# A change to a kernel

A Trainium2 kernel in Tile. Each change is traced through the code before it is run; then its result is given, and at the end why.

## The inputs

From the reference program:

~~~python
D_MODEL = 2048
BATCH = 1
SEQ = 256
DEPTH = 1
GRID_W = 64
GM_GROUPS = 8
GM_HEAD = 128
GM_WIDTH = GM_GROUPS * GM_HEAD
CHUNK = 128
NA_HEADS = 16
NA_HEAD_DIM = 64
NA_WIDTH = NA_HEADS * NA_HEAD_DIM
NA_KR = 8
NA_KC = 16
N_BRANCH = 2
IN_COLS = 2 * GM_WIDTH + 3 * NA_WIDTH + N_BRANCH * D_MODEL
D_FF = 5504
CONV_W = 3
RMS_EPS = 1e-6
LN_EPS = 1e-5
NEG_INF = -1e30
kernel_name = "hybrid_gmlp_natten_convffn_encoder"
_drawn_inputs = setup_inputs
def setup_inputs(seed: int = 0) -> dict:
    key = jax.random.key(seed)
    ks = jax.random.split(key, 17)
    f32 = jnp.float32
    n = lambda k, s: jax.random.normal(k, s, f32)
    return {
        "x": n(ks[0], (BATCH, SEQ, D_MODEL)),
        "norm_mix": 1.0 + 0.1 * n(ks[1], (DEPTH, D_MODEL)),
        "w_in": n(ks[2], (DEPTH, D_MODEL, IN_COLS)) * D_MODEL ** -0.5,
        "gm_ln_g": 1.0 + 0.1 * n(ks[3], (DEPTH, GM_WIDTH)),
        "gm_ln_b": 0.01 * n(ks[4], (DEPTH, GM_WIDTH)),
        "gm_w_s": n(ks[5], (DEPTH, GM_GROUPS, CHUNK, CHUNK)) * CHUNK ** -0.5,
        "gm_b_s": 1.0 + 0.1 * n(ks[6], (DEPTH, GM_GROUPS, CHUNK)),
        "na_rpb": 0.5 * n(ks[7], (DEPTH, NA_HEADS, 2 * NA_KR - 1, 2 * NA_KC - 1)),
        "w_branch": n(ks[8], (DEPTH, GM_WIDTH + NA_WIDTH, D_MODEL)) * GM_WIDTH ** -0.5,
        "w_out": n(ks[9], (DEPTH, D_MODEL, D_MODEL)) * D_MODEL ** -0.5,
        "norm_ffn": 1.0 + 0.1 * n(ks[10], (DEPTH, D_MODEL)),
        "w_up": n(ks[11], (DEPTH, D_MODEL, 2 * D_FF)) * D_MODEL ** -0.5,
        "conv_k": n(ks[12], (DEPTH, CONV_W, 2 * D_FF)) * CONV_W ** -0.5,
        "conv_b": 0.01 * n(ks[13], (DEPTH, 2 * D_FF)),
        "w_down": n(ks[14], (DEPTH, D_FF, D_MODEL)) * D_FF ** -0.5,
        "norm_final": 1.0 + 0.1 * n(ks[15], (D_MODEL,)),
    }
def setup_inputs(seed=0):
    import zlib
    import numpy as np
    out = dict(_drawn_inputs(seed))
    spreads = {}
    factors = {'gm_ln_b': 8.0, 'conv_b': 8.0}
    for name, (base, spread) in spreads.items():
        noise = np.random.default_rng([zlib.crc32(name.encode()), seed]).standard_normal(out[name].shape)
        drawn = base * np.exp(spread * noise) if base else spread * noise
        out[name] = __import__('jax').numpy.asarray(drawn.astype(out[name].dtype))
    for name, factor in factors.items():
        out[name] = (out[name] * factor).astype(out[name].dtype)
    return out
~~~

## The kernel

This version passes the check below. Parts that the changes do not touch are left out, as marked.

~~~python
from contextlib import ExitStack
import concourse.bass as bass
import concourse.tile as tile
from concourse import mybir
from concourse._compat import with_exitstack
from concourse.masks import make_identity
F32 = mybir.dt.float32
BF16 = mybir.dt.bfloat16
F32R = mybir.dt.float32r
AF = mybir.ActivationFunctionType
OP = mybir.AluOpType
AX = mybir.AxisListType
PSUM = bass.MemoryType.PSUM
T = 256
D = 2048
NT = T // 128
KD = D // 128
GMW = 1024
GMG = 8
HEADS = 16
NAW = 1024
DFF = 5504
NF = DFF // 128
IN_COLS = 2 * GMW + 3 * NAW + 2 * D
U0, V0, Q0, K0, VA0, GA0, GB0 = 0, 1024, 2048, 3072, 4096, 5120, 7168
RPB_R, RPB_C = 15, 31
NEG = -1e30
ROWS = T // 64
NBLK = 4
WIN = 32
WIN0 = (0, 8, 24, 32)
HPG = 4
RUN = (ROWS - 1) * RPB_C + WIN
RMS_EPS = 1e-6
LN_EPS = 1e-5
LOAD_AHEAD = 5
SPLIT_AHEAD = 3
WAKE = 9
V_QUADS, V_ORDER = ((5,), (0, 1, 6, 7, 8, 9, 10, 11, 12, 13, 2, 3, 4, 5, 14, 15))
VA_QUADS, VA_ORDER = ((2, 4, 6), (6, 7, 0, 1, 2, 3, 10, 11, 4, 5, 14, 15, 12, 13, 8, 9))
X_TURN = ((0, 0), (3, 1), (4, 2), (5, 3), (1, 4), (2, 5), (6, 6), (7, 9))
SPLIT_TO = (2, 4, 4, 7, 8, 8, 11, 12, 12)
STATS_AT, NORM_AT, LN_AT, LATE_AT, ATTN_AT = ((7, 8, 10, 11, 13, 14, 15, 16), 17, 31, 33, 2)
LOAD_ROWS, LOAD_WS, LOAD_LN, LOAD_LATE = ((8, 11, 14, 17), 30, (24, 26, 28), 20)
GELU_AT = (21, 18)
X_SUMS = ((1, 5, 6), (2, 12, 13), (6, 18, 19))
GATE_KEPT, GATE_MADE = (1, 2, 6), (0, 3, 4)
GATE_QUADS = ((0, 1, 2, 4, 5, 6),) * 2
GATE_ORDER = ((2, 3, 0, 1, 4, 5, 10, 11, 12, 13, 6, 7, 8, 9, 14, 15), (8, 9, 6, 7, 12, 13, 14, 15, 2, 3, 0, 1, 4, 5, 10, 11))
GATE_SPLIT = ({0: (2, 4, 3), 3: (1, 2, 1)}, {3: (2, 2, 2), 0: (4, 2, 1)})
GATE_TILES = (0, 1, 2, 0, 1, 2, 2, 1, 0)
GATE_FIRST = (40, (44, 46, 48, 48), (49, 51))
GATE_JOB = (3, (6, 6, 7, 7), (9, 12))
# ... lines 54 to 66 stand in the diff
DOWN_PAIRS = (3, 5, 6, 7, 9, 10, 11, 13, 14, 15, 17, 18, 19)
DOWN_QUADS = (DOWN_PAIRS, (2, 4, 5, 6, 8, 9, 10, 12, 13, 14, 16, 17, 18))
DOWN_SPLIT = (6, 10, 14, 18)
DOWN_JOBS = ((1, 3), (5, 7), (9, 11), (13, 17))
FIN_AT = 36
@with_exitstack
def trunk_kernel(ctx, tc, x, x_t, vecs, w_in, ln_g, ln_b, w_st, b_s, rpb, w_branch, w_out, w_up, w_down,
                 norm_final, out):
    nc = tc.nc
    ctx.enter_context(tc.manual_schedule())
    def pool(name, side="left", bufs=1, space=None):
        kw = {} if space is None else {"space": space}
        st = ExitStack()
        p = st.enter_context(tc.tile_pool(name=name, bufs=bufs, side=side, reuse_waits="tile", **kw))
        return p, st
    def keep(name, side="left", bufs=1, space=None):
        p, st = pool(name, side, bufs, space)
        ctx.push(st)
        return p
    psum = keep("psum", bufs=8, space=PSUM)
    const = keep("const")
    wpool = keep("weights")
    tmp = keep("tmp")
    hpool = keep("hT")
    turns, turns_st = pool("turns")
    turns = {"p": turns}
    ypool, y_st = pool("yT", "right")
    junk = tmp.tile([128, 512], F32, name="junk")
    def bank():
        return psum.tile([128, 512], F32, name="bank")
    pieces = []
    def plan(src, row0, nk, blocks):
        first = len(pieces)
        for k in range(0, nk, 2):
            pieces.append((src, row0 + k * 128, min(2, nk - k), blocks, 128 * src.shape[-1]))
        return first
    def plan_wide(src, row0, order, c0):
        first = len(pieces)
        for k in order:
            pieces.append((src, row0 + k * 128, 2, (c0, 512, 1, 0), 512))
        return first
    raw, split_t = {}, {}
    whole, units, halved = {}, {}, set()
    n_loaded = [0]
    n_split = [0]
    def load_to(n):
        while n_loaded[0] < min(n, len(pieces)):
            i = n_loaded[0]
            n_loaded[0] += 1
            if i in preload:
                for f in preload[i]:
                    f()
            src, r0, kn, (c0, cn, nb, cs), step = pieces[i]
            if i in halved:
                kn = 1
            w = wpool.tile([128, 2, 512], F32, name="wraw", bufs=LOAD_AHEAD)
            ld = src.shape[-1]
            if i == 0:
                for k in range(kn):
                    nc.sync.dma_start(w[:, k, :cn], src[r0:r0 + 128, c0 + k * step:c0 + k * step + cn])
            elif nb == 1:
                nc.sync.dma_start(
                    w[:, :kn, :cn],
                    bass.AP(tensor=src.tensor, offset=src.offset + r0 * ld + c0,
                            ap=[[ld, 128], [step, kn], [1, cn]]))
            else:
                for b in range(nb):
                    nc.sync.dma_start(
                        w[:, :kn, b * cn:(b + 1) * cn],
                        bass.AP(tensor=src.tensor, offset=src.offset + r0 * ld + c0 + b * cs,
                                ap=[[ld, 128], [step, kn], [1, cn]]))
            raw[i] = w
            if i in whole:
                whole[i] = w
    def split_to(n):
        while n_split[0] < min(n, len(pieces)):
            i = n_split[0]
            n_split[0] += 1
            src, r0, kn, (c0, cn, nb, cs), step = pieces[i]
            w = raw.pop(i)
            h = wpool.tile([128, 2, 512], F32R, name="whi", bufs=SPLIT_AHEAD + 1)
# ... lines 148 to 187 left out
    def spread_products(g, ps, i, h, l):
        kind, n0, nk, m, acts, done = g
        k0 = 2 * (i - n0)
        def high(k):
            for b, p in enumerate(ps):
                nc.tensor.matmul(p, h[:, k - k0, b * 128:(b + 1) * 128], acts(k), start=k == 0, stop=k == nk - 1)
        def low(k):
            for b, p in enumerate(ps):
# ... lines 196 to 221 left out
    def run_group(g, by_block=0):
# ... lines 223 to 226 left out
        for i in range(n0, n1 - by_block):
# ... lines 228 to 231 left out
            if kind == "ws":
                spread_products(g, ps, i, h, l)
                continue
# ... lines 235 to 245 left out
    def wide(src, row0, order, c0, acts, quads, room, done, sums=None, stored=None, split=None, late=False, lead=4, behind=()):
        n0 = plan_wide(src, row0, order, c0)
        boxes = {}
        for q in quads:
# ... lines 250 to 259 left out
            if ready:
# ... lines 261 to 263 left out
                continue
# ... lines 265 to 271 left out
    def sum_acts_at(i, j, box, pair, room, name, early=False):
        at(i, lambda: act_sums(pair(), box, room, early))
# ... lines 274 to 295 left out
    def turned_sums(q, box):
        f, w = mg["f", q], out_sums_room("f", F32)
# ... lines 298 to 331 left out
    def run_wide(g, tail=0):
# ... lines 333 to 348 left out
        for i in range(n0, n1 - tail):
# ... lines 350 to 357 left out
            if q not in quads:
# ... lines 359 to 361 left out
                continue
            st, sp = q == quads[0], q == quads[-1]
            k, k1 = order[2 * q:2 * q + 2]
            if r == 0:
# ... lines 366 to 373 left out
                continue
# ... lines 375 to 597 left out
    at_pool = {}
    def ev_va_sums(P, i):
        def go():
            va = at_pool["va"] = [first_room(n, F32) for n in ("t13", "t24")]
            at_pool["va4"] = [[v[:, c] for c in range(2)] for v in va]
            post_sums(P, at_pool["va4"], junk)
        at(i + 1, go)
    def ev_va(ps, i):
        add_sums(ps, at_pool["va4"])
        va = at_pool["va"]
# ... lines 608 to 610 left out
        def windows(r):
            for b in range(NBLK):
                c0 = (r % 2) * 64 + WIN0[b]
                nc.gpsimd.dma_start(at_pool["v"][r * WIN:(r + 1) * WIN, b, :],
# ... lines 615 to 623 left out
    def ev_qk(j):
        def done(ps, i):
            a = turns["p"].tile([128, 4, T], F32, name="tk")
            for n, p in enumerate(ps):
                nc.scalar.activation(a[:, n], p[:, T:], AF.Copy)
                nc.vector.tensor_add(a[:, n], p[:, :T], a[:, n])
            def spread():
                rb = st1["rb"]
                q = at_pool["p"].tile([128, 2, T], F32, name="qp")
# ... lines 633 to 636 left out
                at_pool["qk", j] = (q, a)
# ... lines 638 to 640 left out
    def bias_start(i, g):
        A = at_pool["p"]
# ... lines 643 to 652 left out
        def keep_window(b):
            t, half = divmod(b, 2)
            own = slice(half * 64, (half + 1) * 64)
            bias = at_pool["bias", g][own, t]
# ... lines 657 to 673 left out
        def mask(t):
            if t == 0:
                at_pool["bias", g] = A.tile([128, NT, HPG, 128], F32, name="bias")
# ... lines 677 to 682 left out
    def attend(j, i):
        A = at_pool["p"]
        box = {}
        last = HEADS // 4 - 1
        def scores():
            q, a = at_pool.pop(("qk", j))
# ... lines 689 to 700 left out
            bias = at_pool["bias", j].rearrange("p t (s m) n -> p s t (m n)", s=2)
# ... lines 702 to 729 left out
        def apply():
            pT = box["pT"]
            pp = bank()
            for m in range(2):
                for b in range(NBLK):
                    for s in range(2):
                        h, q = 4 * j + 2 * m + s, (b % 2) * 64
                        nc.tensor.matmul(pp[s * 64:(s + 1) * 64, m * T + b * 64:m * T + (b + 1) * 64],
                                         at_pool["v"][:, b, h * 64:(h + 1) * 64],
                                         pT[:, 4 * s + 2 * (b // 2) + m, q:q + 64],
                                         start=True, stop=True, skip_group_check=True)
            at_pool["done"] = at_pool.get("done", 0) + 2
            for m in range(2):
                y, v = yT[GMG + 2 * j + m], packed(pp[:, m * T:(m + 1) * T])
                nc.scalar.activation(in_blocks(y[:, 0, :]), v, AF.Copy)
                nc.vector.tensor_sub(in_blocks(y[:, 1, :]), v, in_blocks(y[:, 0, :]).bitcast(F32))
        def point():
            if j > 1:
                at_pool["apply", j - 2]()
            if j:
                at_pool["turn", j - 1]()
            scores()
        def behind():
            at_pool["apply", j - 1]()
            turn()
        at_pool["turn", j], at_pool["apply", j] = turn, apply
        at(i, point)
        for n in range(2):
            at(i + 1 + n, lambda n=n: soft(range(4 * n, 4 * n + 4)))
            at(i + 4 + n, lambda n=n: weigh(range(4 * n, 4 * n + 4)))
        if j == last:
            at(i + 7, behind)
            at(i + 11, apply)
    mg = {}
    def gate_tile(br):
        mg["t", br] = mg["p"].tile([128, NT, 1024], F32, name=f"g{br}")
    def ev_gate(br, j):
        def done(ps, i):
            if j == 0:
                gate_tile(br)
            g = mg[br, j] = mg["t", br][:, :, j * 512:(j + 1) * 512]
            for t in range(NT):
                nc.scalar.activation(g[:, t, :], ps[t], AF.Sigmoid, scale=st1["r"][:, t:t + 1])
        return done
    def ev_gate_sums(br):
        def done(P, i):
            def go():
                gate_tile(br)
                mg["x", br] = [[mg["t", br][:, t, c * 512:(c + 1) * 512] for c in range(2)] for t in range(NT)]
                post_sums(P, mg["x", br], junk)
            at(i + 1, go)
        return done
    def ev_gate_wide(br):
        def done(ps, i):
            g = mg["t", br]
            add_sums(ps, mg["x", br])
            def sigmoid():
                for t in range(NT):
                    nc.scalar.activation(g[:, t, :], g[:, t, :], AF.Sigmoid, scale=st1["r"][:, t:t + 1])
            at(i + 1, sigmoid)
            for c in range(2):
                mg[br, 2 + c] = g[:, :, c * 512:(c + 1) * 512]
        return done
    def ev_branch(br, j):
        def done(ps, i):
            g = mg[br, j]
            for t in range(NT):
                nc.vector.tensor_mul(g[:, t, :], ps[t], g[:, t, :])
            if br == 1:
                both = [g[:, t, :] for t in range(NT)]
                if j == 1:
                    both = [room_f(2 + t) for t in range(NT)]
                mg["both", j] = both
                for t in range(NT):
                    nc.vector.tensor_add(both[t], g[:, t, :], mg[0, j][:, t, :])
                at(i + 1 if j == 3 else g_m2[0][1] + TURN_LATE if j == 1 else i + 2, lambda: turn_m(j))
        return done
    def open_m(half):
        p, mg["m_st", half] = pool(f"mT{half}")
        for c in range(half * 4, half * 4 + 4):
            mg["mT"] += new_pair(p, f"m{c}")
            mg["pairs"].append(pair_of[p, f"m{c}"])
# ... lines 812 to 818 stand in the diff
        ps = [bank() for _ in range(2)]
        for k2, p in enumerate(ps):
            for kk in range(2):
                c = k2 * 2 + kk
                for t in range(NT):
                    nc.tensor.transpose(p[:, kk * T + t * 128:kk * T + (t + 1) * 128],
                                        g[t][:, c * 128:(c + 1) * 128], ident)
        for k2, p in enumerate(ps):
            k = j * 4 + k2 * 2
            if k // 2 in OUT_PAIRS:
                nc.scalar.activation(room_f(k // 2), p, AF.Copy)
            split_pair(p, mg["mT"][k:k + 2], None)
    rs = {}
    def ev_sums(j, room):
        def done(P, i):
            x2 = rs["x2"]
            p1, p5, p6, p7 = P
            x11, x12, x21, x22 = (x2[:, t, c * 512:(c + 1) * 512] for t in range(2) for c in (j, j + 1))
            m = {}
            def first_half():
                ab, cd = room("t13", F32), room("t24", F32)
                m["v"], m["u3"], m["w"] = cd[:, 0], cd[:, 1], ab[:, 0]
                nc.scalar.activation(ab[:, 0], p1, AF.Copy)
                nc.vector.tensor_add(x11, p1, x11)
                nc.vector.tensor_sub(ab[:, 1], ab[:, 0], p6)
                nc.vector.tensor_add(m["v"], p5, ab[:, 1])
                nc.vector.tensor_add(m["u3"], p7, ab[:, 1])
                nc.vector.tensor_add(m["w"], p5, m["u3"])
            def second_half():
                nc.vector.tensor_sub(x12, x12, m["v"])
                nc.vector.tensor_add(x21, x21, m["u3"])
                nc.vector.tensor_sub(x22, x22, m["w"])
            at(i + 1, first_half)
            at(i + 2, second_half)
        return done
    def load_residual(j):
        nc.gpsimd.dma_start(rs["x2"][:, :, j * 512:(j + 1) * 512],
                            bass.AP(tensor=x.tensor, offset=x.offset + j * 512,
                                    ap=[[D, 128], [128 * D, NT], [1, 512]]))
    def ev_out(g):
        def done(ps, i):
            x2 = rs["x2"]
            for t in range(NT):
                for c in range(2):
                    v = x2[:, t, (2 * g + c) * 512:(2 * g + c + 1) * 512]
                    nc.vector.tensor_add(v, ps[t][c], v)
            def squares(j):
                for t in range(NT):
                    nc.scalar.activation(junk, x2[:, t, j * 512:(j + 1) * 512], AF.Square,
                                         accum_out=rs["ss"][:, t, j:j + 1])
            for c in range(2):
                at(i + TURN_X2[g] + c, lambda j=2 * g + c: turn_x2(j))
                at(i + 3 + c, lambda j=2 * g + c: squares(j))
            if g == 1:
                at(i + 5, norm2)
        return done
    def norm2():
        s = const.tile([128, NT], F32, name="ss2")
        nc.vector.tensor_reduce(s, rs["ss"], axis=AX.X, op=OP.add)
        r = rstd("n2", s, D, RMS_EPS)
        at(cur[0] + 3, lambda: rs.__setitem__("rb", bcast_cols(r)))
    def turn_x2(j):
        x2 = rs["x2"]
        for k2 in range(2):
            p = bank()
            for kk in range(2):
                c = j * 4 + k2 * 2 + kk
                for t in range(NT):
                    nc.tensor.transpose(p[:, kk * T + t * 128:kk * T + (t + 1) * 128],
                                        x2[:, t, c * 128:(c + 1) * 128], ident)
            k = j * 4 + k2 * 2
            rs["h", k], rs["h", k + 1] = new_pair(hpool, f"h{k // 2}")
            split_pair(p, (rs["h", k], rs["h", k + 1]), gffn[:, k:k + 2])
    ff = {}
    def ev_up(f0, nb):
        def done(ps, i):
            n = nb
            a = []
            own = {}
            for p in ps:
# ... lines 899 to 943 left out
        nc.scalar.activation(junk, columns_of(t, j) if v is None else v, AF.Square, accum_out=fin["ss"][:, t, j:j + 1])
# ... lines 945 to 1021 left out
    w_br, w_o, w_u, w_d = w_branch[0], w_out[0], w_up[0], w_down[0]
# ... lines 1023 to 1037 left out
    for n, (q, i, j) in enumerate(X_SUMS):
        sum_acts_at(i, j, first_sums[2 * q], lambda q=q: q,
                    lambda name, dt, i=i: first_room("s2" if name == "f" and i < 16 else name, dt), f"s{n}", True)
    g_u = [stationary(w_in2, 0, KD, U0 + j * 512, 512, 1, 0, xt, ev_u(j)) for j in range(2)]
    def g_qk(j):
        return stationary(w_in2, 0, KD, Q0 + j * 256, 256, 2, K0 - Q0, xt, ev_qk(j))
    def g_gate(br, j):
        return natural(w_in2, 0, KD, (GA0, GB0)[br] + j * 512, 512, xt, ev_gate(br, j))
    def g_branch(br, j):
        return natural(w_br, br * 1024, 8, j * 512, 512, lambda k: yT[br * 8 + k], ev_branch(br, j))
    g_at = [g_qk(0), g_gate(0, 0), g_qk(1), g_gate(1, 0), g_qk(2), g_gate(0, 1), g_qk(3), g_gate(1, 1),
            g_branch(0, 0), g_branch(0, 1)]
    g_m = [g_branch(1, 0), g_branch(1, 1)]
    m_sums = {2 * q: {} for q in OUT_PAIRS}
    g_kept, x_kept = {}, {}
    gate_turn, gate_held = [0], {}
    def split_read(kept, g, tile_of, queue=nc.gpsimd):
        def read(pair, box, n):
            u = box.setdefault("u", [])
            u.append([tile_of(pair, p + n) for p in "hl"])
            for t, src in zip(u[-1], kept[pair, g][n]):
                queue.dma_start(t.bitcast(F32), src)
            if len(u) == 2:
                split_sums(box, u)
        return read
    def kept_sums(pair, box):
        held = [s for p, s in gate_held.values() if p == pair]
        if held:
            box["s"] = held[0]
            return
        n = GATE_TILES[gate_turn[0]]
        gate_turn[0] += 1
        o = sums_room(f"s{n}", F32R)
        nc.sync.dma_start(o.bitcast(F32), x_kept[pair])
        box["s"] = sums_of(o)
        gate_held[n] = pair, box["s"]
    g_gw = [wide(w_in2, 0, GATE_ORDER[br], (GA0, GB0)[br] + 1024, xt, GATE_QUADS[br], sums_room,
                 (ev_gate_sums(br), ev_gate_wide(br)), stored=kept_sums, lead=(2, 4)[br], behind=((), (0,))[br],
                 split=(GATE_SPLIT[br], split_read(g_kept, br, lambda pair, name: sums_room("k" + name, F32R), nc.sync)))
            for br in range(2)]
    g_m2 = [g_branch(br, j) for j in (2, 3) for br in range(2)]
    out_room = {n: f"h{m}" for m, n in enumerate(("s0", "s1", "s2", "s3", "h13", "l13", "h24", "l24"))}
    def out_sums_room(name, dt):
        if name in ("s0", "s1", "s2", "s3"):
            return hpool.tile([128, 2, 512], dt, name=out_room[name])
        return sums_room("l24" if name == "f" else name, dt)
    def split_ahead(src, kept, room, high, queue, pair, g, c0, load_at, adds, splits, later, raw=None, last=False):
        box = {}
        def load():
            w = box["w"] = (at_pool[raw] if raw else room()).tile([128, 4, 512], F32, name="tw")
            ld = src.shape[-1]
            queue.dma_start(w, bass.AP(tensor=src.tensor, offset=src.offset + pair * 256 * ld + c0,
                                           ap=[[ld, 128], [128 * ld, 2], [1, 1024]]))
        def add(d, a, b):
            w = box["w"]
            nc.vector.tensor_add(w[:, d], w[:, a], w[:, b])
        def split(c):
            w = box["w"][:, c:c + 2]
            h = box[c] = room().tile([128, 2, 512], F32R, name=high(c))
            nc.scalar.activation(h, w, AF.Copy)
            nc.vector.tensor_sub(w.bitcast(F32R), w, h.bitcast(F32))
        def write(c, n):
            for dst, v in zip(kept[pair, g][n], (box[c].bitcast(F32), box["w"][:, c:c + 2])):
                queue.dma_start(dst, v)
        at(load_at, load)
        for i, (d, a, b) in zip(adds, ((0, 0, 1), (1, 1, 3), (3, 0, 3), (2, 2, 3))):
            if last:
                at(i - 1, lambda i=i, d=d, a=a, b=b: at(i, lambda: add(d, a, b)))
            else:
                at(i, lambda d=d, a=a, b=b: add(d, a, b))
        for i, c, name in zip(splits, (0, 2), ("13", "24")):
            at(i, lambda c=c: split(c))
            at(i + later, lambda c=c, name=name: write(c, name))
    def split_rows(name, pair, g):
        return {m: [dram.tile([128, 2, 512], F32, name=f"{name}_{h}{m}_{pair}_{g}") for h in "hl"]
                for m in ("13", "24")}
    def out_split_tile(pair, name):
        if pair == OUT_SET:
            return hpool.tile([128, 2, 512], F32R, name=out_room[name])
        return rs["twice"].tile([128, 2, 512], F32R, name=name)
    t_kept = {}
# ... lines 1119 to 1126 stand in the diff
    for n, (pair, br) in enumerate((pair, br) for br in range(2) for pair in GATE_SPLIT[br]):
        g_kept[pair, br] = split_rows("gate", pair, br)
        i, (a, b, c) = (g_at[2 * n][1], GATE_JOB) if n else (0, GATE_FIRST)
        split_ahead(w_in2, g_kept, lambda: at_pool["jobs"],
                    lambda c: f"th{c}", nc.sync, pair, br, (GA0, GB0)[br] + 1024, i + a, [i + k for k in b],
                    [i + k for k in c], 3, "jobs2" if n else "jobs")
    def keep_sums(q):
        nc.gpsimd.dma_start(x_kept[q], first_sums[2 * q]["tile"].bitcast(F32))
    for n, q in enumerate(GATE_KEPT):
        at(KEEP_AT[n], lambda q=q: keep_sums(q))
    for q in GATE_KEPT + GATE_MADE:
        x_kept[q] = dram.tile([128, 2, 512], F32, name=f"xsums{q}")
    def sums_job(q, i, j, tiles):
        box = {}
        def sums():
            w, box["o"] = tiles()
            box["w"], a = w, x_pairs[q]
            f = w[:, 0].rearrange("p (k t) -> p k t", k=2)
            nc.vector.tensor_add(f, a[:, :, 0, :].bitcast(F32), a[:, :, 1, :].bitcast(F32))
            act_blocks(w[:, 1], *(f[:, k, t * 128:(t + 1) * 128] for k in range(2) for t in range(2)))
        def split():
            w, o = box["w"], box["o"]
            nc.scalar.activation(o[:, 0], w[:, 1], AF.Copy)
            nc.vector.tensor_sub(o[:, 1], w[:, 1], o[:, 0].bitcast(F32))
        at(i, sums)
        at(j, split)
        at(j + 2, lambda: nc.gpsimd.dma_start(x_kept[q], box["o"].bitcast(F32)))
    def in_y(names):
        return [ypool.tile([128, 2, 512], dt, name=n) for n, dt in zip(names, (F32, F32R))]
    def in_jobs():
        t = at_pool["jobs2"].tile([128, 4, 512], F32, name="tw")
        return t[:, :2], t[:, 2:].bitcast(F32R)
    for q, i, j, w, o in GATE_SUMS:
        sums_job(q, i, j, lambda w=w, o=o: in_y((w, o)))
    sums_job(GATE_MADE[-1], g_at[8][1] + GATE_LATE, g_at[8][1] + GATE_LATE + 1, in_jobs)
    for n, q in enumerate(OUT_PAIRS):
        i = g_m2[0][1] + OUT_SUMS[n]
        at(i, lambda n=n, q=q: turned_sums(q, m_sums[2 * q]))
        at(i + 1, lambda n=n, q=q: act_sums_split(m_sums[2 * q], out_sums_room, f"s{n}"))
    g_up = []
    for f in range(0, NF, 2):
        nb = min(2, NF - f)
        g_up.append(stationary(w_u, 0, KD, f * 128, nb * 128, 2, DFF, lambda k: rs["h", k], ev_up(f, nb)))
    h_room = {n: f"h{i}" for i, n in enumerate(("t13", "t24", "h13", "h24", "l13", "l24", "s0", "s1"))}
    def down_room(name, dt):
        return hpool.tile([128, 2, 512], dt, name=h_room[name])
    def stored(pair, box):
        n = ff["turn"] = (ff.get("turn", -1) + 1) % 3
        o = ff["twice"].tile([128, 2, 512], F32R, name="s2") if n == 2 else down_room(f"s{n}", F32R)
        nc.gpsimd.dma_start(o.bitcast(F32), ff["kept"][pair])
        box["s"] = sums_of(o)
    def down_split_tile(pair, name):
        return ff["twice"].tile([128, 2, 512], F32R, name=name)
    d_kept = {}
    def down_order(g):
        free = [p for p in range(NF // 2) if p not in DOWN_PAIRS]
        kept = list(DOWN_PAIRS)
        pairs = [(kept if q in DOWN_QUADS[g] else free).pop(0) for q in range(NF // 2)]
        return tuple(2 * p + kk for p in pairs for kk in range(2)) + (NF - 1,)
    g_dn = [wide(w_d, 0, down_order(g), g * 1024, lambda k: ff["a"][k], DOWN_QUADS[g], down_room,
                 (ev_sums(2 * g, down_room), ev_down if g == 0 else finish), stored=stored,
                 split=({p: (6, 6) for p in DOWN_SPLIT}, split_read(d_kept, g, down_split_tile))) for g in range(2)]
    ff["kept"] = {p: dram.tile([128, 2, 512], F32, name=f"sums{p}") for p in DOWN_PAIRS}
    for p, turn in zip(DOWN_SPLIT, DOWN_JOBS):
        for g in range(2):
            d_kept[p, g] = split_rows("down", p, g)
            i = g_up[turn[g]][1]
            split_ahead(w_d, d_kept, lambda: ff["more"], lambda c: "so", nc.gpsimd, p, g, g * 1024, i, range(i + 6, i + 10), (i + 10, i + 12), 0)
    first_chunk = X_TURN[1][0]
    preload[2] = [lambda: load_xt(2 * first_chunk, 1)]
    preload[3] = [lambda: load_xt(2 * first_chunk + 1, 1)]
    for n, (c, _) in enumerate(X_TURN[2:]):
        preload.setdefault(n + 4, []).append(lambda c=c: load_xt(2 * c, 2))
    for n, i in enumerate(LOAD_ROWS):
        preload.setdefault(i, []).append(lambda n=n: load_x(512 * n, 512))
    at(0, lambda: x_split(0))
    at(0, lambda: split_to(1))
    at(1, lambda: x_split(2 * first_chunk))
    at(1, lambda: split_to(3))
    at(1, lambda: x_split(2 * first_chunk + 1))
    for c, i in X_TURN[2:]:
        at(i, lambda c=c: x_chunk(c))
    def x_stats(c, t):
        nc.scalar.activation(junk, xs[:, t, c * 512:(c + 1) * 512], AF.Square, accum_out=xsq[:, t, c:c + 1])
    for n, i in enumerate(STATS_AT):
        at(i, lambda n=n: x_stats(*divmod(n, 2)))
# ... lines 1213 to 1221 left out
    for n, (dst, src) in enumerate(((gm_pool["g"], ln_g), (gm_pool["b"], ln_b),
# ... lines 1223 to 1226 left out
    def open_attn():
        xin_st.close()
        A, at_pool["st"] = pool("attn")
        at_pool["p"] = A
        at_pool["v"] = A.tile([128, NBLK, NAW], F32, name="vw")
        bias_start(g_u[1][1] + 2, 0)
        at_pool["jobs"], at_pool["jobs_st"] = pool("jobs")
# ... lines 1234 to 1238 left out
    run_group(g_at[0])
    G_st.close()
    at_pool["jobs2"], jobs2_st = pool("jobs2")
    mg["p"], mg_st = pool("merge", "right")
    mg["fp"], f_st = pool("turned", "right")
    for g in g_at[1:]:
        run_group(g)
    run_group(g_m[0])
    assert at_pool["done"] == HEADS // 2
    jobs2_st.close()
    at_pool["jobs_st"].close()
    at_pool["st"].close()
# ... lines 1251 to 1278 left out
    for half in (1, 0):
        mg["m_st", half].close()
# ... lines 1281 to 1320 left out
def kernel(**inputs):
# ... lines 1322 to 1339 left out
    for i, (shape, dtype) in enumerate(_OUTS):
# ... lines 1341 to 1347 left out
~~~

## The check

Each version is built for the chip and then run in the instruction-level simulator with its race detector on. The run must end, and the outputs must be finite and agree with the reference within bounds. A version can fail by a data race, a semaphore race, a deadlock, NaN or inf, wrong values, a read of memory that it has not written, or a refusal by the build. The simulator fills memory that was never written with NaN and refuses most reads of bytes that still belong to an earlier tile. Tile gives a tile its slot at its first write; tiles of one tag take their slots in the order in which the code first writes them, while other ready work may be reordered; a deadlock over slots is found when the kernel is built.

## Change 1, to the kernel above

~~~diff
--- before.py
+++ after.py
@@ -54,13 +54,14 @@
 GATE_SUMS = ((0, 38, 40, "y4", "y5"), (3, 39, 40, "y6", "y7"))
 GATE_LATE, Y_LATE, TURN_LATE = 7, 44, 2
 KEEP_AT = (22, 25, 29)
-OUT_PAIRS = (0, 1, 2, 3, 4)
-OUT_SUMS = (1, 3, 6, 9, 13)
-OUT_QUADS = ((1, 2, 3, 4, 5),) * 2
-OUT_ORDER = ((10, 11, 0, 1, 6, 7, 2, 3, 8, 9, 4, 5, 12, 13, 14, 15),) * 2
+OUT_PAIRS = (0, 1, 2, 3, 4, 5)
+OUT_SUMS = (1, 3, 6, 9, 13, 14)
+OUT_QUADS = ((1, 2, 3, 4, 5), (1, 2, 3, 4, 5, 6))
+OUT_ORDER = ((10, 11, 0, 1, 6, 7, 2, 3, 8, 9, 4, 5, 12, 13, 14, 15), (12, 13, 10, 11, 0, 1, 6, 7, 2, 3, 8, 9, 4, 5, 14, 15))
 OUT_SET = 3
 OUT_JOB = (10, (15, 15, 15, 15), (17, 20))
-OUT_SPLIT = ({3: (16, 14), 4: (5, 5)}, {3: (12, 10), 4: (12, 10)})
+OUT_SPLIT = ({3: (16, 14), 4: (5, 5)}, {5: (8, 7), 3: (10, 9), 4: (6, 5)})
+OUT_THIRD = (5, 1), 8, (10, 10, 11, 11), (12, 13)
 TURN_X2 = (13, 1)
 Y_GAP = 224
 PAD = 16
@@ -812,7 +813,7 @@
     mg["mT"], mg["pairs"] = [], []
     def room_f(q):
         if ("f", q) not in mg:
-            mg["f", q] = mg["fp"].tile([128, 512], F32, name=f"f{q}")
+            mg["f", q] = mg["fp"].tile([128, 512], F32, name=f"f{q % 5}")
         return mg["f", q]
     def turn_m(j):
         g = mg["both", j]
@@ -1119,8 +1120,15 @@
     g_o = [wide(w_o, 0, OUT_ORDER[g], g * 1024, lambda k: mg["mT"][k], OUT_QUADS[g], sums_room,
                 (ev_sums(2 * g, sums_room), ev_out(g)), m_sums, split=(OUT_SPLIT[g], split_read(t_kept, g, out_split_tile)), late=g == 0) for g in range(2)]
     dram = keep("dram", space=bass.MemoryType.DRAM)
-    for n, (pair, g) in enumerate((pair, g) for g in range(2) for pair in OUT_SPLIT[g]):
+    third, load_third, add_third, split_third = OUT_THIRD
+    out_jobs = [(pair, g) for g in range(2) for pair in OUT_SPLIT[g] if (pair, g) != third]
+    for n, (pair, g) in enumerate([*out_jobs, third]):
         t_kept[pair, g] = split_rows("out", pair, g)
+        if (pair, g) == third:
+            i = g_at[0][1]
+            split_ahead(w_o, t_kept, lambda: at_pool["jobs"], lambda c: f"th{c}", nc.gpsimd, pair, g, g * 1024, i + load_third,
+                        [i + a for a in add_third], [i + a for a in split_third], 0, raw="jobs2")
+            continue
         i = g_at[2 * n][1]
         split_ahead(w_o, t_kept, lambda: at_pool["jobs"], lambda c: f"th{c}", nc.sync, pair, g, g * 1024, i + OUT_JOB[0], [i + a for a in OUT_JOB[1]],
                     [i + a for a in OUT_JOB[2]], 4, last=True)
~~~

### Trace

1. The hunks in order.
- Constants: `OUT_PAIRS` gains 5 and `OUT_SUMS` gains 14. For g=1, `OUT_QUADS` becomes 1..6, `OUT_ORDER` starts with 12, 13 and `OUT_SPLIT` gains pair 5. `OUT_THIRD` is new.
- `room_f`: the name becomes `f{q % 5}`, so pairs 0 and 5 share tag f0 in pool "turned".
- Job loop: four jobs keep their places. Job (5, 1) gets its own `split_ahead` with raw tile "tw" from `jobs2`, highs th0 and th2 from `jobs`, the gpsimd queue and new DRAM tiles.

2. Orders and pairs. For g=1, q0..q7 are pairs 6, 5, 0, 3, 1, 4, 2, 7. Quads 1..6 are therefore pairs 5, 0, 3, 1, 4, 2, exactly the six in `OUT_PAIRS`. For g=0, quads 1..5 are 0, 3, 1, 4, 2 and pair 5 goes direct at q0. All sixteen tiles occur once, and `m_sums` has key 10. The arithmetic is consistent.

3. Does f5 overwrite f0 while f0 is still wanted? With S as `g_m2[0][1]`, `turned_sums(0, ..)` is posted at S+1. Pair 5 is j=2, k2=1. `g_branch(1, 2)` spans S+4..S+7 (`nk` 8, two per piece), and its turn is posted at i+2, about S+9. f0's printed reader has been issued by then. Pairs 2 and 3 used as `both` keep tags f2 and f3. This closes on `OUT_SUMS[0]` = 1.

4. Temporary "f" of the sums. `act_sums_split` of pair 4 and `turned_sums` of pair 5 both fall at S+14. The loop registers n=4's i+1 before n=5's i, so if callbacks run in registration order, the old `l24` is read first. Pair 5's split at S+15 is the last trip of the sixteen-piece span. Name "s5" goes through `out_sums_room` to `sums_room`, whose body is left out, so its room cannot be formed here. "s4" already took that path.

5. Third job, by step. `g_at[0]` has eight pieces, i..i+7, and `jobs2` is opened after `run_group(g_at[0])`. The load at i+8 is the first trip of `g_at[1]`, so the key exists. Adds are at 10, 10, 11, 11, splits at 12 and 13, and the writes follow at the same indices, registered after their splits. The next `jobs2` "tw" is gate job n=1 at `g_at[2][1]` + 3 = i+19. Out job 0 uses th0 at i+17. With `g_at[0][1]` taken as 48 (16+16+16 pieces before it), the first gate job uses th0 and th2 at 49 and 51 and writes them at 52 and 54, before 60 and 61.

6. Are the operands of that job legal? The DMA reads rows 1280..1535 and columns 1024..2047 of `w_o`, inside 2048 × 2048. Adds run on VectorE over SBUF and the split is the existing ACT and DVE pair. `t_kept[5, 1]` is created before the read, with distinct names `out_h13_5_1` and so on.

7. Readback tiles in `rs["twice"]`. If the leads count steps before the quad, then with s as the start of `g_o[1]`, pair 5 (q1, s+2) loads at about s-6. Pair 4 of g=0 sits at q4, s-8..s-7, and is finished. Pair 4 of g=1 (q5, s+10) loads at about s+4, after pair 5's use at s+2..s+3. These intervals fit.

8. What else depended on the sums of g=1 ending at q5? They now end at q6, steps s+12 and s+13. `TURN_X2 = (13, 1)` is unchanged. `ev_out(0)` posts `at(i + TURN_X2[g] + c, .. turn_x2(j))`, and that work runs inside `g_o[1]`. Its resources must be recounted.

9. PSUM first. `psum = keep("psum", bufs=8, space=PSUM)`, and each `bank()` takes [128, 512] fp32, one whole 2 KiB bank as the Trainium skill describes it; there are eight per partition. In `g_o[1]`, `ev_out` unpacks `ps[t][c]`, four banks opened from direct q0 and kept to the end. `ev_sums` unpacks `p1, p5, p6, p7 = P`, four more, accumulated across the quads and read only in `first_half`, at the step after the sums end. That is 4+4 = 8 with no spare. Before the change P was complete at s+11 and read at s+12; now it is complete at s+13 and read at s+14.

10. When does `turn_x2(0)` come? `done(ps, i)` receives the step, as `at(i + 1, go)` elsewhere suggests. If `ev_out(0)` gets its last step, i = s-1, the turns are posted at s+12 and s+13. With i = s they fall at s+13 and s+14. Callbacks precede a step's products: `at(0, lambda: x_split(0))` must fill the operand of step 0. Either way, the first turn's `p = bank()` and transposes enter the TensorE queue before the products of q6 at s+13.

11. Can those transposes proceed? They need a ninth bank. The only banks due to fall free are P's, which need `first_half` at s+14, which needs q6's matmuls. Those matmuls stand behind the transposes on TensorE, whose matmuls the Trainium skill says start and complete in program order; `manual_schedule` suggests the written order is kept. Transpose waits for P's release, release waits for `first_half`, which needs q6's products at s+13 for all of P but p1 and stands behind the turn's own `split_pair`; both wait for the transpose: a closed cycle. Formerly q5's products at s+11 were already ahead, so the transposes only waited on DVE and ACT.

12. A second hold at the same place. `out_room` puts s2 in hpool tag h2. Pair 2 moved from q5 to q6, so s2 is read until s+13. `turn_x2(1)` writes h2 and h3 at s+13 under i = s-1, before that read is issued. It points to the same wait over a slot.

13. What might undo this? `late=g == 0` is handled in left-out lines and could shift `ev_out(0)`'s i. At `i` = s+1 the first turn lands at s+14, behind q6's products but in the step of `first_half`, and step 12's hold vanishes. The printed lines do not settle that shift.

14. Weighing. The new job, f0 sharing and readback intervals hold by printed indices, while room for s5 is unseen. The strongest fault is the unmoved `TURN_X2`, asking for a PSUM bank while all eight are held, four of them by sums that now run two steps longer. The forecast is a deadlock over slots found at the build, with the hidden effect of `late` as the main way to a pass.

Verdict before the run: it deadlocks (chance of passing: 36 in 100).

### Result

The version deadlocked.

~~~text
DeadlockException: Deadlock detected!
Tile bank_5941 (needed by I-5942, InstMatmult from kernel.py::888) is waiting for a slot of tag 'bank' (without tag= or offset=, a tile's tag is its name) of pool 'psum' (bufs=8); all of that tag's slots are held by bank_5661, bank_5662, bank_5663, bank_5664, bank_5715, bank_5716, bank_5717, bank_5718.
Tile wraw_6151 (needed by I-6152, InstDMACopy from kernel.py::135) is waiting for a slot of tag 'wraw' (without tag= or offset=, a tile's tag is its name) of pool 'weights' (bufs=5); all of that tag's slots are held by wraw_5934, wraw_5973, wraw_6020, wraw_6081, wraw_6100.
If the tiles on a line above must be live at the same time, raise bufs= for their tag or give some of them another tag.
  line 1351, in kernel: with _tile.TileContext(nc) as tc:
~~~

## Trying a fix

Steps 8 to 11 found it. bank_5941 is the ninth bank, asked for by the transpose of turn_x2(0); the eight holders fit ps (5661 to 5664) and P (5715 to 5718). P now ends two steps later, so TURN_X2[0] must move by two as well.

~~~diff
--- before.py
+++ after.py
@@ -63,5 +63,5 @@
 OUT_SPLIT = ({3: (16, 14), 4: (5, 5)}, {5: (8, 7), 3: (10, 9), 4: (6, 5)})
 OUT_THIRD = (5, 1), 8, (10, 10, 11, 11), (12, 13)
-TURN_X2 = (13, 1)
+TURN_X2 = (15, 1)
 Y_GAP = 224
 PAD = 16
~~~

With 15 the first turn again stands one or two steps behind first_half, likely at s+15 or s+16, so P's banks have a release queued ahead of it, and s2 in h2 is read before turn_x2(1) writes there. The new risk is the later edge: g_up reads h0 at s+16 and h2 at s+18, and banks of both groups meet there. Callbacks come before products, so this likely holds, but late and the room for s5 are unseen. Chance of passing: 73 in 100.

The patched version passed the check.

The pass confirms that moving both turns of `ev_out(0)` two steps later clears the build's deadlock and exposes no second fault; the patched version was not run on a chip. The patch cures the fault and keeps the whole change, giving up two steps of lead for those turns before `g_up`. An offset of 14 was not run. By step 10's two readings of `i`, an offset of 15 puts the first turn at s+14 or s+15, in the step of `first_half` or one step behind it, and not at s+15 or s+16 as the try says. These steps and the late edge in `g_up` rest on left-out lines.

## Why change 1 failed

The deciding rule is the message's: a tile waits while every slot of its tag is held. `bufs=8` is in the code, and the Trainium skill's page on PSUM gives eight 2 KiB banks per partition. Before the change the sums ended at q5, so their last products were already ahead of the transposes, and the banks of `P` came free without any product queued behind those transposes. With q6 added, the last products into `P`, all but p1's, stand behind the transposes, and `first_half`, which reads all of `P`, stands behind the turn's own `split_pair`, so the ninth bank waits for a release that waits for the transposes.

On a chip. The build stops while the instructions are being ordered, so no program exists and nothing reaches a chip.

The trace in hindsight. The forecast was right. Steps 9 to 11 decided it, and the count of step 9 matches the message.

Step 13's open doubt, that `late=g == 0` "could shift `ev_out(0)`'s i" enough to undo the cycle, is settled: it did not. Steps 10, 11 and 13 inferred callback order and the index `i` with the help of left-out lines; the result supports the conclusion, not each index.

Step 12's second hold, tag h2, is not in the message and was not run separately. The patched version moves those turns by two steps as well, so `turn_x2(1)` likely comes after q6's read. Step 5's start of 48 and step 7's reading of the leads also rested on left-out lines, and the pass proves neither index alone.

To carry over. When a change lengthens an accumulation that holds PSUM banks, recount the banks live at each callback scheduled by a fixed step offset. Check that every `bank()` call between the old and new end still finds a free slot, or waits only for a release that needs no work queued behind it.
